# A change to a kernel

A Trainium2 kernel in raw Bass. Each change is traced through the code before it is run; then its result is given, and at the end why.

## The inputs

From the reference program:

~~~python
D_MODEL = 1024
BATCH = 1
SEQ = 256
DEPTH = 2
CHUNK = 64
N_A = DEPTH // 2
N_B = DEPTH - N_A
N_DENSE = (DEPTH + 1) // 2
N_MOE = DEPTH // 2
GMLP_CHUNK = 128
A_FFN = 6 * D_MODEL
A_HALF = A_FFN // 2
A_GROUPS = 8
A_GROUP_DIM = A_HALF // A_GROUPS
B_HEAD_DIM = 64
B_HEADS = D_MODEL // B_HEAD_DIM
Q_BLOCK = 128
D_FF = ((8 * D_MODEL // 3 + 255) // 256) * 256
N_EXPERTS = 8
TOP_K = 2
D_EXPERT = 7 * D_MODEL // 2
RMS_EPS = 1e-6
NEG_INF = -1e30
DEPTH_2 = 1
MIX_WIDTH = D_MODEL
ATT_HEADS = 8
ATT_HEAD_DIM = 64
ATT_W = ATT_HEADS * ATT_HEAD_DIM
ROPE_DIM = ATT_HEAD_DIM // 4
ROPE_THETA = 500000.0
MOBA_BLOCK = 256
MOBA_TOPK = 3
Q_BLOCK_2 = 64
MLSTM_HEADS = 4
MLSTM_QK_DIM = 64
MLSTM_V_DIM = 128
ML_QK_W = MLSTM_HEADS * MLSTM_QK_DIM
ML_V_W = MLSTM_HEADS * MLSTM_V_DIM
MLSTM_CHUNK = 64
D_FF_2 = 4 * D_MODEL
EPS = 1e-6
IN_SPLITS = (ATT_W, ATT_W, ATT_W, ML_QK_W, ML_QK_W, ML_V_W, ML_V_W, MLSTM_HEADS, MLSTM_HEADS)
_drawn_inputs = setup_inputs
def setup_inputs(seed=0):
    out = dict(first_inputs(seed))
    for name, value in second_inputs(seed + 1).items():
        if name != "x":
            out[name + "_2"] = value
    return out
def setup_inputs(seed=0):
    import zlib
    import numpy as np
    out = dict(_drawn_inputs(seed))
    spreads = {}
    factors = {'kv_norm_g': 8.0,
     'kv_b_f': 2.775,
     'k_norm_g': 2.831,
     'b_norm_g': 3.402,
     'q_norm_g': 8.0,
     'b_igate_2': 64.0,
     'g_mlstm_out_2': 66.917,
     'g_mix_post_2': 54.525,
     'g_mlp_pre_2': 55.826,
     'g_mlp_post_2': 84.64,
     'm_norm_g': 4.067}
    for name, (base, spread) in spreads.items():
        noise = np.random.default_rng([zlib.crc32(name.encode()), seed]).standard_normal(out[name].shape)
        drawn = base * np.exp(spread * noise) if base else spread * noise
        out[name] = __import__('jax').numpy.asarray(drawn.astype(out[name].dtype))
    for name, factor in factors.items():
        out[name] = (out[name] * factor).astype(out[name].dtype)
    return out
~~~

## The kernel

This version passes the check below. Parts that the changes do not touch are left out, as marked.

~~~python
from contextlib import ExitStack
import math
import numpy as np
import concourse.bass as bass
from concourse import mybir
ALU = mybir.AluOpType
ACT = mybir.ActivationFunctionType
F32 = mybir.dt.float32
I32 = mybir.dt.int32
U32 = mybir.dt.uint32
F32R = mybir.dt.float32r
AX_X = mybir.AxisListType.X
P = 128
S = 256
NT = S // P
D = 1024
KD = D // P
BANK = 512
SLAB = KD * BANK
# ... lines 20 to 37 left out
E = 8
# ... lines 39 to 56 left out
UNITS_OF = [(kind, s, part) for kind, s in ORDER for part in range(UP_PARTS if kind == "up" else DOWN_PARTS)]
UNIT = SLAB // 2
UNITS = len(UNITS_OF)
# ... lines 60 to 62 left out
LEAD = 2
# ... lines 64 to 76 left out
    at = 16 * s + 4 * q + kk
# ... lines 78 to 132 left out
        self.eng, self.sem, self.n, self.offset = eng, sem, 0, 0
# ... lines 134 to 137 left out
def build(nc, t, out):
    with ExitStack() as ctx:
        def sb(name, shape, dt=F32):
            return ctx.enter_context(nc.sbuf_tensor(name, shape, dt))
        def sem(name):
            return ctx.enter_context(nc.semaphore(name))
        arena_at = -(-nc.sbuf_base // 32) * 32
        ctx.enter_context(nc.sbuf_tensor("arena", [P, SLOTS * SLAB + NT * ROW + 32 * S + KD * S + 8], F32))
# ... lines 146 to 150 left out
        e_arrived = [place(half_ring, b * half_ring, f"e_arrived{b}", F32) for b in range(2)]
        e_low = [place(half_ring, b * half_ring, f"e_low{b}", F32R) for b in range(2)]
# ... lines 153 to 168 left out
        ident = sb("ident", [P, P])
# ... lines 170 to 190 left out
        G = [ctx.enter_context(nc.psum_tensor(f"G{i}", [P, BANK], F32)) for i in range(4)]
        SM = [ctx.enter_context(nc.psum_tensor(f"SM{i}", [P, BANK], F32)) for i in range(2)]
        T = [ctx.enter_context(nc.psum_tensor(f"T{i}", [P, BANK], F32)) for i in range(2)]
# ... lines 194 to 199 left out
        xT_lo = xT_lo_all[:, :].rearrange("p (k s) -> p k s", s=S)
# ... lines 201 to 246 left out
        h_ready = sem("h_ready")
# ... lines 248 to 288 left out
        def columns_phase(name):
            ph = Phase(name)
            ph.full, ph.done, ph.half_used = sem(f"{name}_full"), sem(f"{name}_done"), sem(f"{name}_half_used")
# ... lines 292 to 303 left out
        split_copied = sem("split_copied")
# ... lines 305 to 307 left out
        def consumed(eng, n):
# ... lines 309 to 315 left out
            elif u % 2:
                eng.wait_ge(ph.full, 2 * (u // 2 + 1))
# ... lines 318 to 393 left out
        class Attention:
            def __init__(self, name):
                self.full = sem(f"{name}_logits_full")
# ... lines 397 to 413 left out
        e_hi = sem("expert_hi")
        e_lo = sem("expert_lo")
# ... lines 416 to 422 left out
        y_lo_ready = sem("y_lo_ready")
# ... lines 424 to 437 left out
        y_hi = work_r[:, 0:D]
        routeT = work_r[:, 1024:1280]
        pick = work_all[:, 1280:1536].rearrange("p (c s) -> p c s", c=NT)
        y_lo = work_r[:, 1536:2560]
# ... lines 442 to 447 left out
        COLS = 2 * E + 1
# ... lines 449 to 467 left out
        b_out = t["b_w_out"][0].rearrange("(s k p) n -> s p k n", p=P, k=2)
        m_in = t["m_w_in"][0].rearrange("e (k p) (b n) -> e p k b n", p=P, b=2)
        m_out = t["m_w_out"][0].rearrange("e (s k p) n -> e s p k n", p=P, k=2)
        w_in2 = t["w_in_2"][0].rearrange("(k p) n -> p k n", p=P)
        w_out2 = t["w_out_2"][0].rearrange("(s k p) n -> s p k n", p=P, k=2)
# ... lines 473 to 478 stand in the diff
            nc.tensor.matmul(SM[1][:, n:2 * n], ones[:, :], x[:, 0, :], start=True, stop=False)
            return nc.tensor.matmul(SM[1][:, n:2 * n], upto[:, :], x[:, 1, :], start=False, stop=True)
        v_squared = sem("v_squared")
        gap_diff = sem("gap_diff")
        def log_sigmoid(dve, V, steps, z, w, dst, ez_ready, ez1_ready, ln_ready, logf_ready, n, z_ready):
# ... lines 484 to 487 left out
            V.scalar_tensor_tensor(out=dst, in0=z, scalar=0.0, in1=w, op0=ALU.min, op1=ALU.subtract).then_inc(logf_ready, 1)
# ... lines 489 to 494 left out
        def e_consumed(eng, it, n):
# ... lines 496 to 498 left out
            elif kind == "up":
                eng.wait_ge(up_full, it * UPS + (s + 1))
            elif n < UNITS - 1:
# ... lines 502 to 504 left out
        def e_raw(n, memory):
            at = n % RAW_E % SLOTS
            return memory[n % RAW_E // SLOTS][:, at * UNIT:(at + 1) * UNIT]
        def e_hi_unit(n):
            at = HI_PLACE[n % UNITS]
            return e_high[:, at * UNIT:(at + 1) * UNIT]
        def e_make_hi(act, it, n):
            act.wait_ge(e_landed[n % RAW_E // 2], it * (64 * (UNITS // RAW_E)) + 64 * (n // RAW_E + 1))
            if n >= max(HI_ROUNDS):
                e_consumed(act, it, max(m for m in range(n) if HI_PLACE[m % UNITS] == HI_PLACE[n % UNITS]))
            elif n >= LEAD:
# ... lines 516 to 525 stand in the diff
            elif p == 0:
                eng.wait_ge(y_full, it * 2)
            else:
                eng.wait_ge(down_used, it * (2 * DOWNS - 1))
        def second_head_copy(copy, mul, g, bank):
            if g < 12:
                dst = hT[0:HD, 2 * g:2 * g + 2, :]
                src = bank[0:HD, :].rearrange("p (h s) -> p h s", h=2)
# ... lines 534 to 536 left out
            return copy(hT[0:2, 2 * g:2 * g + 2, :], bank[0:2, :].rearrange("p (h s) -> p h s", h=2))
        block = ctx.enter_context(nc.Block())
        @block.sync
        def _(sp):
# ... lines 541 to 547 left out
            def load(n):
# ... lines 549 to 554 left out
                elif ph is fu:
# ... lines 556 to 558 left out
                else:
                    src, shift = qk_columns(s) if ph is qk else columns[ph.name]
                    sp.dma_start(at[:, 0:4 * w].rearrange("p (k n) -> p k n", k=4),
                                 src[:, 4 * half:4 * half + 4, shift + s * w:shift + (s + 1) * w]).then_inc(landed, 16)
                if ph is au and half == 0:
# ... lines 564 to 619 left out
            for b in range(4):
                at = slice(b % 2 * BANK, (b % 2 + 1) * BANK)
                sp.wait_ge(h_ready, 20 + b + 1)
# ... lines 623 to 625 left out
        def _(pool):
# ... lines 627 to 671 left out
            nc.gpsimd.memset(y_lo.bitcast(F32), 0.0).then_inc(y_lo_ready, 1)
            nc.gpsimd.memset(routeT.bitcast(F32), 0.0).then_inc(y_lo_ready, 1)
# ... lines 674 to 678 left out
            rounds = pool.value_load(rounds_i[0:1, 0:1], min_val=1, max_val=2)
            with pool.Fori(0, rounds * E) as it:
# ... lines 681 to 685 left out
            pool.wait_ge(pr.full, 2)
# ... lines 687 to 690 left out
        def _(act):
# ... lines 692 to 698 left out
            def odd_turn(tf, tc, g, copy):
                act.wait_ge(tf, g + 1)
                copy(T[1]).then_inc(tc[1], 1)
            def square(c, ready=None, junk=None):
                if ready is not None:
                    act.wait_ge(h_ready, ready)
                nc.scalar.activation(xn[:, c, :] if junk is None else junk, h[:, c, :], ACT.Square, accum_out=ss[:, c:c + 1]).then_inc(squares_ready, 1)
            def high_turn(tf, g, c, gc):
                for j in range(2):
                    act.wait_ge(tf, g + j + 1)
                    at = slice(c * P, (c + 1) * P)
                    if gc is None:
                        ins = nc.scalar.copy(xT_hi[:, 4 * j:4 * j + 4, at], T[j][:, :].rearrange("p (k s) -> p k s", k=4))
# ... lines 712 to 717 stand in the diff
                    make_both(make_high, act, after, 0)
                for c in range(NT):
                    high_turn(tf, base + 2 * c, c, gc)
                    square(c, ready + 2 * c + 2)
                    take_root(1)
            def scaled_high(c):
                for j in range(2):
                    act.wait_ge(scaled_ready, 2 * c + j + 1)
                    at = slice(c * P, (c + 1) * P)
                    nc.scalar.copy(xT_hi[:, 4 * j:4 * j + 4, at], x_scaled[:, 4 * j:4 * j + 4, at]).then_inc(split_copied, 1)
            base = 0
            act.wait_ge(consts_ready, 1)
            nc.scalar.mul(root[:, 0:1], ident[:, 0:1], 1.0)
# ... lines 731 to 739 left out
            def spatial_copies():
                act.wait_ge(turned, base + 2)
                for j in range(2):
                    nc.scalar.copy(wsT[:, j * BANK:(j + 1) * BANK], T[j][:, :]).then_inc(turned_copied[j], 1)
            def high_norm_copies(tf, base, gc):
                for j in range(4):
                    act.wait_ge(tf, base + j + 1)
                    if gc is None:
                        nc.scalar.copy(xT_hi_all[:, 2 * j * S:2 * (j + 1) * S], T[j % 2][:, :]).then_inc(split_copied, 1)
                        continue
                    for k in (2 * j, 2 * j + 1):
                        ins = nc.scalar.mul(xT_hi[:, k, :], T[j % 2][:, (k % 2) * S:(k % 2 + 1) * S], gains[:, gc + k:gc + k + 1])
                    ins.then_inc(split_copied, 1)
            def gelu_v(s, c):
                act.wait_ge(av.full, 2 * s + c + 1)
# ... lines 755 to 765 left out
            def hidden_high(tf, g, s, par, per, to=None):
                act.wait_ge(tf, g + 1)
                nc.scalar.copy((to or hT_hi)[:, s * per:(s + 1) * per, par * P:(par + 1) * P],
                               T[par][:, 0:per * P].rearrange("p (k s) -> p k s", k=per)).then_inc(split_copied, 1)
# ... lines 770 to 772 left out
            for s in range(au.slabs):
# ... lines 774 to 777 left out
                for c in range(NT):
                    n = 2 * s + c
                    act.wait_ge(au.full, n + 1)
# ... lines 781 to 789 left out
            def silu(s, c):
                n = 2 * s + c
                act.wait_ge(fu.full, n + 1)
# ... lines 793 to 815 left out
            def qk_copy(s, c):
                n = 2 * s + c
                what, half = QKVG[s], QKVG[:s].count(QKVG[s])
                act.wait_ge(qk.full, n + 1)
# ... lines 820 to 842 left out
            def step(u):
                w = u - 2
                if 0 <= w < 2 * HEADS:
# ... lines 846 to 850 left out
                    nc.scalar.copy(turned_p[:, w % 4, 0:nk], T[g % 2][:, 0:nk]).then_inc(turned_copied[g % 2], 1)
# ... lines 852 to 875 left out
            def gated_high(j):
                act.wait_ge(turned, base + j + 1)
                nc.scalar.copy(hT_hi[:, 2 * j:2 * j + 2, :], T[j % 2][:, :].rearrange("p (k s) -> p k s", k=2)).then_inc(split_copied, 1)
# ... lines 879 to 916 left out
            rounds = act.value_load(rounds_i[0:1, 0:1], min_val=1, max_val=2)
            with act.Fori(0, rounds * E) as it:
# ... lines 919 to 934 left out
                for b in range(2):
                    act.wait_ge(y_full, it * 2 + b + 1)
                    nc.scalar.copy(y_hi[:, b * BANK:(b + 1) * BANK], SM[b][:, :]).then_inc(y_hi_ready, 1)
# ... lines 938 to 942 left out
            def pr_copy(s, c):
                act.wait_ge(pr.full, 2 * s + c + 1)
# ... lines 945 to 952 left out
            def turn2_copies(at):
                what = TURNS2_AT.get(at - 1, ("",))
                if what[0] == "h":
# ... lines 956 to 959 left out
                    second_head_copy(nc.scalar.copy, nc.scalar.mul, what[2], T[g % 2]).then_inc(turned2_copied[g % 2], 1)
                elif what[0] == "att":
                    g = TURN2_NO[what]
                    act.wait_ge(turned2, pr_base + g + 1)
                    nc.scalar.copy(hT_hi[:, 0:4, what[1] * P:(what[1] + 1) * P],
                                   T[g % 2][:, :].rearrange("p (k s) -> p k s", k=4)).then_inc(split_copied, 1)
            def step2(u):
                w = u - 2
                if 0 <= w < UNITS2:
# ... lines 969 to 972 left out
                    nc.scalar.copy(turned_p[:, w % 4, 0:nk], T[g % 2][:, 0:nk]).then_inc(turned2_copied[g % 2], 1)
# ... lines 974 to 1009 left out
            def mixed_high(c):
# ... lines 1011 to 1015 left out
                ins.then_inc(split_copied, 1)
            def post_norm_squares(full, c):
                for b in (2 * c, 2 * c + 1):
                    act.wait_ge(down_full, full + b + 1)
# ... lines 1020 to 1040 left out
            def relu(s, c):
                n = 2 * s + c
                act.wait_ge(mu.full, n + 1)
# ... lines 1044 to 1061 left out
        def _(pe):
            def turn(tf, tc, g, blocks):
                if not isinstance(g, int) or g >= 2:
                    pe.wait_ge(tc[par(g)], half(g))
                at = 0
                for src in blocks:
                    k = src.shape[-1]
                    ins = nc.tensor.transpose(T[par(g)][0:k, at:at + P], src, ident[:, :])
                    at += P
                ins.then_inc(tf, 1)
# ... lines 1072 to 1084 left out
            def tile_turns(tf, tc, base, c, ready=None):
                for j in range(2):
                    if ready is not None:
                        pe.wait_ge(h_ready, ready + 2 * c + j + 1)
# ... lines 1089 to 1097 left out
            def split_ready(n):
                if early(n):
                    pe.wait_ge(e_lo, rounds * (E * UNITS) + (n - MOE_AFTER + 1))
                else:
                    pe.wait_ge(dense_lo, split_count(n))
            def split_first(ph, tc, base, other_tile, late=0):
                for c in range(NT):
                    for part in range(2):
# ... lines 1106 to 1115 left out
                        if part:
                            ins.then_inc(ph.full, 1)
# ... lines 1118 to 1121 left out
            def split_use(ph, s, between=None):
                for part in range(2):
# ... lines 1124 to 1126 left out
                    for c in range(NT):
# ... lines 1128 to 1135 left out
                        if part:
                            ins.then_inc(ph.full, 1)
# ... lines 1138 to 1181 left out
            def keep_busy(bank, n):
                for _ in range(n):
                    nc.tensor.transpose(bank[:, 0:P], ident[:, :], ident[:, :])
            pe.wait_ge(consts_ready, 1)
            pe.wait_ge(first_rows_landed, 16)
            nc.tensor.transpose(SM[0][:, 0:KD], gain_rows[0:KD, :], ident[0:KD, 0:KD]).then_inc(gains_turned, 1)
# ... lines 1188 to 1197 left out
            def first_slab():
                for part in range(2):
# ... lines 1200 to 1206 left out
                    ins.then_inc(av.full if part else raw_used, 1)
                    if part == 0:
                        second_tile()
                for part in range(2):
# ... lines 1211 to 1218 left out
                    ins.then_inc(av.full if part else av.half_used, 1)
# ... lines 1220 to 1225 left out
            nc.tensor.transpose(SM[0][:, 0:74], gain_rows[:, :], ident[0:74, 0:74]).then_inc(gains_turned, 1)
# ... lines 1227 to 1293 left out
            def step(u):
                if u < 2 * HEADS:
# ... lines 1296 to 1301 left out
                    nc.tensor.matmul(G[2 + u % 2][:, 0:nk], hT[0:AUG, HEADS + hd, q * P:(q + 1) * P], hT[0:AUG, hd, 0:nk],
                                     start=True, stop=True).then_inc(att1.full, 1)
# ... lines 1304 to 1325 left out
            for s in range(qk.slabs):
                for q in range(4):
# ... lines 1328 to 1335 left out
                    for kk in range(4):
# ... lines 1337 to 1340 left out
                        if kk == 3 and part:
                            ins.then_inc(qk.full, 1)
# ... lines 1343 to 1372 left out
            def router(c):
                for j in range(2):
                    pe.wait_ge(tc[j], base // 2 + c + 1)
                chunks(SM[c][:, 0:E], xT, c, w_router, E).then_inc(logits_full, 1)
            def later_turn(j):
                pe.wait_ge(h_ready, 8 + 2 + j + 1)
                turn(tf, tc, base + 2 + j, [h[:, 1, k * P:(k + 1) * P] for k in range(4 * j, 4 * j + 4)])
            later_turn(0)
            keep_busy(G[1], 4)
# ... lines 1382 to 1384 left out
            keep_busy(T[0], 8)
            base += 4
            pe.wait_ge(sel_ready, 1)
            nc.tensor.matmul(G[0][:, 0:E], upto[:, :], sel[:, 0, :], start=True, stop=True)
            nc.tensor.matmul(G[0][:, E:2 * E], ones[:, :], sel[:, 0, :], start=True, stop=False)
            pe.wait_ge(sel_ready, 2)
            nc.tensor.matmul(G[0][:, E:2 * E], upto[:, :], sel[:, 1, :], start=False, stop=True).then_inc(ranks_full, 1)
            nc.tensor.matmul(G[1][:, 0:E], ones[:, :], sel[:, 0, :], start=True, stop=False)
            nc.tensor.matmul(G[1][:, 0:E], ones[:, :], sel[:, 1, :], start=False, stop=True).then_inc(small_full, 1)
# ... lines 1394 to 1401 left out
            def next_tokens(it):
                pe.wait_ge(pick_ready, it + 2)
                pe.wait_ge(e_turned_lo, it * DOWNS + 2)
                for c in range(NT):
                    ins = nc.tensor.matmul(T[0][:, 0:1], pick[:, c, :], token[:, c:c + 1], start=(c == 0), stop=(c == NT - 1))
                ins.then_inc(index_full, 1)
            def turn_rows(it):
                pe.wait_ge(rows_landed, it * 16 + 16)
                for k in range(KD):
                    ins = nc.tensor.transpose(G[2 + k // 4][:, k % 4 * P:(k % 4 + 1) * P], xn[:, 0, k * P:(k + 1) * P], ident[:, :])
                    if k % 4 == 3:
# ... lines 1413 to 1422 stand in the diff
                    pe.wait_ge(pick_ready, it + 1)
                    blocks = [pick[:, c, :] for c in range(NT)]
                else:
                    if what == 3:
                        pe.wait_ge(index_ready, it + 1)
# ... lines 1428 to 1433 left out
                for n, src in enumerate(blocks):
                    ins = nc.tensor.transpose(T[g % 2][:, n * P:(n + 1) * P], src, ident[:, :])
                ins.then_inc(e_turned, 1)
            keep_busy(T[0], 5)
# ... lines 1438 to 1441 left out
            rounds = pe.value_load(rounds_i[0:1, 0:1], min_val=1, max_val=2)
            with pe.Fori(0, rounds * E) as it:
                for n, (kind, s, part) in enumerate(UNITS_OF):
                    w_hi, w_lo = e_hi_unit(n), e_raw(n, e_low)
                    if kind == "up":
# ... lines 1447 to 1450 left out
                        pe.wait_ge(e_lo, it * UNITS + (n + 1))
                        for kk in range(2):
                            k = 2 * part + kk
                            for b in range(2):
                                at = slice((2 * kk + b) * BANK, (2 * kk + b + 1) * BANK)
# ... lines 1456 to 1458 left out
                        if s == 0 and part == 1:
                            pe.wait_ge(y_lo_ready, it * 2 + 2)
                            scatter(0, scatter_full, SM)
                        if s == 0 and part == 3:
                            pe.wait_ge(scatter_added, it * 4 + 2)
                            scatter(1, scatter_full, SM)
# ... lines 1465 to 1473 left out
                    else:
# ... lines 1475 to 1481 left out
                        pe.wait_ge(e_lo, it * UNITS + (n + 1))
                        for kk in range(2):
                            k = 2 * part + kk
                            for b in range(2):
                                at = slice(kk * D + b * BANK, kk * D + (b + 1) * BANK)
                                ins = three_products(SM[b][:, :], e_hT_hi[:, s % 2, k * P:(k + 1) * P],
                                                     e_hT_lo[:, s % 2, k * P:(k + 1) * P], w_hi[:, at], w_lo[:, at],
                                                     s == 0 and k == 0, final and kk == 1)
                                if final and kk == 1:
# ... lines 1491 to 1503 stand in the diff
            def added_turns2(ready, base, c):
                tile_turns(tf, tc, base, c, ready)
            pr_base = base + 4
            def gate_sums():
                pe.wait_ge(logf_ready, 2)
                running_sums(pe, xn[:, 1, 576:576 + 8].rearrange("p (c n) -> p c n", c=NT), ML_H).then_inc(small_full, 1)
            def turns2_at(at):
                what, *which = TURNS2_AT.get(at, ("",))
                for n in which:
# ... lines 1513 to 1515 left out
                    elif n < 12:
# ... lines 1517 to 1526 left out
                    turn(tf, tc, pr_base + TURN2_NO[what, n], blocks)
            def step2(u):
                if u < UNITS2:
                    hd, q, nk = scores2(u)
                    bank = G[2 + u % 2]
# ... lines 1532 to 1538 left out
                    elif u >= 2:
                        pe.wait_ge(weights_ready, u - 2 * ATT_H - 1)
                    if u < 2 * ATT_H:
                        ins = nc.tensor.matmul(bank[:, 0:nk], hT[0:AUG, hd, q * P:(q + 1) * P], hT[0:AUG, ATT_H + hd, 0:nk],
                                               start=True, stop=True)
                    else:
                        nc.tensor.matmul(bank[:, 0:nk], hT[0:AUG, 24 + hd, q * P:(q + 1) * P], hT[0:AUG, 28 + hd, 0:nk],
                                         start=True, stop=True)
                        ins = nc.tensor.matmul(bank[:, S:S + nk], hT[0:AUG, 16 + hd, q * P:(q + 1) * P], hT[0:AUG, 20 + hd, 0:nk],
                                               start=True, stop=True)
                    ins.then_inc(att2.full, 1)
                w = u - 2
                if 0 <= w < UNITS2:
# ... lines 1552 to 1556 left out
                    turn(tf, tc, pr_base + TURN2_NO["p", w], [weights2(w, nk)[:, k * P:(k + 1) * P] for k in range(nk // P)])
                w = u - 3
                if 0 <= w < UNITS2:
# ... lines 1560 to 1568 left out
                    if w >= 2:
                        pe.wait_ge(att2.out_done, w - 1)
                    width, first = (HD, V2) if w < 2 * ATT_H else (ML_V, MV)
                    for k in range(nk // P):
                        ins = nc.tensor.matmul(SM[w % 2][:, 0:width], turned_p[:, w % 4, k * P:(k + 1) * P],
# ... lines 1574 to 1588 stand in the diff
                k = 4 * part + kk
                ins = three_products(G[c][:, :], xT_hi[:, k, c * P:(c + 1) * P], xT_lo[:, k, c * P:(c + 1) * P],
                                     w_hi[:, kk * BANK:(kk + 1) * BANK], w_lo[:, kk * BANK:(kk + 1) * BANK],
                                     k == 0, k == KD - 1)
                if kk == 3 and part:
                    ins.then_inc(pr.full, 1)
                elif kk == 3 and c:
# ... lines 1596 to 1599 left out
                if at == 3:
                    added_turns2(12, base, 1)
                elif 12 <= at < 16:
# ... lines 1603 to 1605 left out
                elif at == 28:
                    gate_sums()
            def mixed_products(u, c, kk, b):
                n = po.first + u
                k = 2 * u + kk
                at = slice(kk * D + b * BANK, kk * D + (b + 1) * BANK)
# ... lines 1612 to 1619 left out
            def mixed_unit(u, c, banks=range(2)):
                for b in banks:
# ... lines 1622 to 1666 left out
        def _(dve):
# ... lines 1668 to 1671 left out
            def even_turn(tf, tc, g, copy):
                dve.wait_ge(tf, g + 1)
                copy(T[0]).then_inc(tc[0], 1)
# ... lines 1675 to 1692 left out
                steps.then(V.tensor_scalar(near, near, -0.5, 1.5, ALU.mult, ALU.add))
                return V.tensor_tensor(r, r, near, ALU.mult)
            squared = [0]
            def norm_rstd(c):
                squared[0] += 1
# ... lines 1698 to 1716 stand in the diff
                for j in range(4):
                    dve.wait_ge(split_copied, high_parts[0] + j + 1)
                    if gc is None:
                        at = slice(2 * j * S, 2 * (j + 1) * S)
                        ins = V.tensor_tensor(xT_lo_all[:, at], T[j % 2][:, :], xT_hi_all[:, at].bitcast(F32), ALU.subtract)
                    else:
                        for k in (2 * j, 2 * j + 1):
                            ins = V.scalar_tensor_tensor(out=xT_lo[:, k, :], in0=T[j % 2][:, (k % 2) * S:(k % 2 + 1) * S],
                                                         scalar=gains[:, gc + k:gc + k + 1], in1=xT_hi[:, k, :].bitcast(F32),
                                                         op0=ALU.mult, op1=ALU.subtract)
                    ins.then_inc(tc[j % 2], 1)
                high_parts[0] += 4
            def sum_parts(tc, groups):
                for q in range(2):
                    dve.wait_ge(tc[q], groups // 2)
                V.tensor_tensor(xT_sum_all[:, :], xT_hi_all[:, :].bitcast(F32), xT_lo_all[:, :].bitcast(F32), ALU.add
                                ).then_inc(sum_ready, 1)
            def norm(tc, gc, add, after=None, ahead=False):
# ... lines 1735 to 1743 stand in the diff
                low_turn(tc, 1, gc)
                norm_rstd(1)
            def hidden_low(tc, s, par, per, to=None):
                high_parts[0] += 1
                dve.wait_ge(split_copied, high_parts[0])
                at = (slice(s * per, (s + 1) * per), slice(par * P, (par + 1) * P))
                src = T[par][:, 0:per * P].rearrange("p (k s) -> p k s", k=per)
                high = hT_hi[:, at[0], at[1]].bitcast(F32)
                dst = to if to is not None else hT_lo[:, at[0], at[1]]
                V.tensor_tensor(dst, src, high, ALU.subtract).then_inc(tc[par], 1)
# ... lines 1754 to 1756 left out
            def add_down(full, c):
                for b in (2 * c, 2 * c + 1):
                    dve.wait_ge(down_full, full + b + 1)
                    dst = h[:, c, (b % 2) * BANK:(b % 2 + 1) * BANK]
                    V.tensor_tensor(dst, dst, G[b][:, :], ALU.add).then_inc(h_ready, 1)
# ... lines 1762 to 1764 left out
            V.tensor_copy(gains[:, 0:KD], SM[0][:, 0:KD]).then_inc(gains_ready, 1)
            dve.wait_ge(gains_ready, 1)
            def scale_turn(c):
                for j in range(2):
                    dve.wait_ge(tf, 2 * c + j + 1)
                    V.tensor_tensor(x_scaled[:, 4 * j:4 * j + 4, c * P:(c + 1) * P], T[j][:, :].rearrange("p (k s) -> p k s", k=4),
                                    gains[:, 4 * j:4 * j + 4].rearrange("p (k s) -> p k s", s=1).to_broadcast([P, 4, P]),
                                    ALU.mult).then_inc(scaled_ready, 1)
            def scaled_low(c):
                for j in range(2):
                    high_parts[0] += 1
                    dve.wait_ge(split_copied, high_parts[0])
                    at = slice(c * P, (c + 1) * P)
                    V.tensor_tensor(xT_lo[:, 4 * j:4 * j + 4, at], x_scaled[:, 4 * j:4 * j + 4, at],
                                    xT_hi[:, 4 * j:4 * j + 4, at].bitcast(F32), ALU.subtract).then_inc(tc[j], 1)
# ... lines 1780 to 1787 left out
            dve.wait_ge(av.full, 1)
# ... lines 1789 to 1826 left out
            for s in range(au.slabs):
# ... lines 1828 to 1832 left out
                for c in range(NT):
# ... lines 1834 to 1839 left out
                    V.tensor_tensor(mixed, SM[c][:, 0:GDIM], at, ALU.mult).then_inc(mixed_read, 1)
# ... lines 1841 to 1926 left out
            def head_norms(p):
# ... lines 1928 to 1934 left out
                if p == 0:
                    dve.wait_ge(small_full, 2)
                    V.tensor_copy(cum, SM[1][:, 0:2 * HEADS]).then_inc(sums_copied, 1)
# ... lines 1938 to 1957 left out
            def step(u):
                if u < 2 * HEADS:
                    q = u % 2
                    nk = P * (q + 1)
                    dve.wait_ge(att1.full, u + 1)
# ... lines 1963 to 1966 left out
                if 0 <= w < 2 * HEADS:
# ... lines 1968 to 1971 left out
                    V.tensor_scalar(out_of(hd, q), SM[q][:, 0:HD], rinv[:, w:w + 1], 0.5, ALU.mult, ALU.mult).then_inc(att1.out_done, 1)
# ... lines 1973 to 2001 left out
            def gated_low2(j):
                high_parts[0] += 1
                dve.wait_ge(split_copied, high_parts[0])
                V.tensor_tensor(hT_hi[:, HEADS + 2 * j:HEADS + 2 * j + 2, :], T[j % 2][:, :].rearrange("p (k s) -> p k s", k=2),
                                hT_hi[:, 2 * j:2 * j + 2, :].bitcast(F32), ALU.subtract).then_inc(tc[j % 2], 1)
# ... lines 2007 to 2059 left out
            def e_turn(it, p):
# ... lines 2061 to 2063 left out
                V.tensor_tensor(e_hT_lo[:, p % 2, :], T[g % 2][:, :], e_hT_hi[:, p % 2, :].bitcast(F32), ALU.subtract
# ... lines 2065 to 2069 left out
            V.tensor_tensor(gap, top8[:, :, 1], top8[:, :, 0], ALU.subtract).then_inc(gap_diff, 1)
            dve.wait_ge(small_full, 3)
            steps.then(V.tensor_reduce(total, G[1][:, 0:E], AX_X, ALU.max))
            steps.then(V.tensor_scalar(roundsf, total, float(P), 1.0, ALU.is_gt, ALU.add))
            steps.then(V.tensor_copy(rounds_i[:, 0:1], roundsf))
            steps.then(V.tensor_scalar(roundsf, roundsf, float(E), -1.0, ALU.mult, ALU.add))
# ... lines 2076 to 2078 left out
            steps.then(V.tensor_scalar(rank[:, :, E:2 * E], rank[:, :, 0:E], float(-P), None, ALU.add))
# ... lines 2080 to 2083 left out
            steps.then(V.tensor_tensor(g1, g1, g2, ALU.subtract))
            for c in range(NT):
                steps.then(V.tensor_scalar(best[:, c, :], best[:, c, :], g1[:, c:c + 1], None, ALU.mult))
                steps.then(V.scalar_tensor_tensor(out=gate[:, c, 1:E + 1], in0=sel[:, c, :], scalar=g2[:, c:c + 1], in1=best[:, c, :],
                                                  op0=ALU.mult, op1=ALU.add))
            steps.then(V.tensor_copy(gate[:, :, E + 1:2 * E + 1], gate[:, :, 1:E + 1]))
            dve.wait_ge(rounds_ready, 1)
            rounds = dve.value_load(rounds_i[0:1, 0:1], min_val=1, max_val=2)
            with dve.Fori(0, rounds * E) as it:
                for n in range(0, UNITS, 2):
                    kind, s, part = UNITS_OF[n]
                    if (kind, s, part) == ("up", 4, 0):
# ... lines 2096 to 2102 stand in the diff
                    if kind == "up" and s == 0:
                        c = part // 2
                        for b in range(2):
                            dve.wait_ge(scatter_full, it * 4 + 2 * c + b + 1)
                            dst = h[:, c, b * BANK:(b + 1) * BANK]
                            V.scalar_tensor_tensor(out=dst, in0=SM[b][:, :], scalar=gate[:, c, bass.ds(it, 1)], in1=dst,
# ... lines 2109 to 2118 left out
                                        ).then_inc(up_read, 1)
                        if s == 2:
                            dve.wait_ge(e_turned, it * len(TURNS) + TURN_OF["route"] + 1)
                            make_pick(it + 1)
                for b in range(2):
# ... lines 2124 to 2132 stand in the diff
            tf, tc = turned2, turned2_copied
            base = 0
            norm(tc, GC["pre2"], last_added, ahead=True)
            base += 4
            pr_base = base
# ... lines 2138 to 2142 left out
            def gate_sums():
                dve.wait_ge(small_full, 4)
                for c in range(NT):
                    for to, at in ((gi, 0), (z2, ML_H)):
                        ins = V.scalar_tensor_tensor(out=to[:, c, :], in0=SM[0][:, 2 * ML_H * c + at:2 * ML_H * c + at + ML_H],
                                                     scalar=rstd[:, c:c + 1], in1=b_if[:, at:at + ML_H], op0=ALU.mult, op1=ALU.add)
                ins.then_inc(z_ready, 1)
            def gate_columns():
# ... lines 2151 to 2153 left out
                steps.then(V.tensor_copy(bsum, SM[1][:, 0:2 * ML_H]))
                V.tensor_scalar(minus_bsum, bsum, -1.0, None, ALU.mult)
                for c in range(NT):
                    B = bsum[:, ML_H * c:ML_H * (c + 1)].rearrange("p (h e) -> p h e", e=1)
                    V.tensor_copy(two[:, c, 0, :, 0:1], B)
                    ins = V.tensor_tensor(two[:, c, 1, :, 1:2], gi[:, c, :].rearrange("p (h e) -> p h e", e=1), B, ALU.subtract)
# ... lines 2160 to 2174 left out
            def turn2_copies(at):
                what = TURNS2_AT.get(at - 1, ("",))
                if what[0] == "h":
# ... lines 2178 to 2181 left out
                    second_head_copy(V.tensor_copy, lambda o, i_, s_: V.tensor_scalar(o, i_, s_, None, ALU.mult),
                                     what[1], T[g % 2]).then_inc(tc[g % 2], 1)
                elif what[0] == "att":
                    g, c = TURN2_NO[what], what[1]
                    high_parts[0] += 1
                    dve.wait_ge(split_copied, high_parts[0])
                    V.tensor_tensor(mixed_lo[:, 0:4, c * P:(c + 1) * P], T[g % 2][:, :].rearrange("p (k s) -> p k s", k=4),
                                    hT_hi[:, 0:4, c * P:(c + 1) * P].bitcast(F32), ALU.subtract).then_inc(tc[g % 2], 1)
            def step2(u):
                if u < UNITS2:
                    q, nk = scores2(u)[1:]
                    m = u - 2 * ATT_H
                    dve.wait_ge(att2.full, u + 1)
# ... lines 2195 to 2245 left out
            def mixed_low_half(c):
                g = TURN2_NO["hm", c]
                high_parts[0] += 1
                dve.wait_ge(split_copied, high_parts[0])
# ... lines 2250 to 2288 left out
            def post_norm(nth, gain, c):
# ... lines 2290 to 2306 left out
                for b in range(2):
                    dst = h[:, c, b * BANK:(b + 1) * BANK]
                    V.scalar_tensor_tensor(out=dst, in0=xn[:, c, b * BANK:(b + 1) * BANK], scalar=r, in1=dst,
                                           op0=ALU.mult, op1=ALU.add).then_inc(h_ready, 1)
# ... lines 2311 to 2353 left out
~~~

## The check

Each version is built for the chip and then run in the instruction-level simulator with its race detector on. The run must end, and the outputs must be finite and agree with the reference within bounds. A version can fail by a data race, a semaphore race, a deadlock, NaN or inf, wrong values, a read of memory that it has not written, or a refusal by the build. The simulator fills memory that was never written with NaN and refuses most reads of bytes that still belong to an earlier tile.

## Change 1, to the kernel above

~~~diff
--- before.py
+++ after.py
@@ -473,6 +473,9 @@
         w_up2 = t["w_up_2"][0].rearrange("(k p) n -> p k n", p=P)
         w_down2 = t["w_down_2"][0].rearrange("(s k p) n -> s p k n", p=P, k=2)
         last_scatter = sem("last_scatter")
+        chunk_high = sem("chunk_high")
+        chunk_low = sem("chunk_low")
+        first_turned = sem("first_turned")
         logits_full = sem("logits_full")
         def running_sums(pe, x, n):
             nc.tensor.matmul(SM[1][:, 0:n], upto[:, :], x[:, 0, :], start=True, stop=True)
@@ -516,10 +519,15 @@
                 act.wait_ge(down_used, it * (2 * DOWNS - 1))
                 act.wait_ge(y_full, it * 2)
             nc.scalar.copy(e_hi_unit(n), e_raw(n, e_arrived)).then_inc(e_hi, 1)
-        def e_make_lo(dve, it, n):
-            dve.wait_ge(e_hi, it * UNITS + (n + 1))
-            nc.vector.tensor_tensor(e_raw(n, e_low), e_raw(n, e_arrived), e_hi_unit(n).bitcast(F32), ALU.subtract
-                                    ).then_inc(e_lo, 1)
+        def e_make_lo(dve, it, n, halves=None):
+            if halves is None or 0 in halves:
+                dve.wait_ge(e_hi, it * UNITS + (n + 1))
+            for i in (0,) if halves is None else halves:
+                at = slice(0, UNIT) if halves is None else slice(i * UNIT // 2, (i + 1) * UNIT // 2)
+                ins = nc.vector.tensor_tensor(e_raw(n, e_low)[:, at], e_raw(n, e_arrived)[:, at], e_hi_unit(n)[:, at].bitcast(F32),
+                                              ALU.subtract)
+            if halves is None or 1 in halves:
+                ins.then_inc(e_lo, 1)
         def expert_hidden_free(eng, it, p):
             if p >= 2:
                 eng.wait_ge(down_used, it * (2 * DOWNS - 1) + 2 * (p - 1))
@@ -712,6 +720,8 @@
                     else:
                         for k in range(4 * j, 4 * j + 4):
                             ins = nc.scalar.mul(xT_hi[:, k, at], T[j][:, k % 4 * P:(k % 4 + 1) * P], gains[:, gc + k:gc + k + 1])
+                            if c == 0 and k < 3:
+                                ins.then_inc(chunk_high, 1)
                     ins.then_inc(split_copied, 1)
             def norm(ready, tf, base, gc, after=None):
                 if after is not None:
@@ -1413,10 +1423,12 @@
                         ins.then_inc(gather_full, 1)
             def scatter(c, full, banks):
                 for b in range(2):
-                    at = slice(b * BANK, (b + 1) * BANK)
-                    nc.tensor.matmul(banks[b][:, :], routeT[:, c * P:(c + 1) * P], y_hi[:, at], start=True, stop=False)
-                    nc.tensor.matmul(banks[b][:, :], routeT[:, c * P:(c + 1) * P], y_lo[:, at], start=False, stop=True
-                                     ).then_inc(full, 1)
+                    scatter_bank(c, b, full, banks[b])
+            def scatter_bank(c, b, full, bank):
+                at = slice(b * BANK, (b + 1) * BANK)
+                nc.tensor.matmul(bank[:, :], routeT[:, c * P:(c + 1) * P], y_hi[:, at], start=True, stop=False)
+                nc.tensor.matmul(bank[:, :], routeT[:, c * P:(c + 1) * P], y_lo[:, at], start=False, stop=True
+                                 ).then_inc(full, 1)
             def e_turn(it, what):
                 g = TURN_OF[what]
                 if what == "route":
@@ -1491,13 +1503,16 @@
                                     ins.then_inc(y_full, 1)
                         if not final:
                             ins.then_inc(down_used, 1)
-            keep_busy(G[1], 14)
+            keep_busy(G[1], 9)
             for b in range(2):
-                pe.wait_ge(y_lo_ready, rounds * (2 * E) + 2)
                 pe.wait_ge(gathered[b], rounds * (2 * E) + 2)
             pe.wait_ge(e_turned_hi, rounds * (E * len(TURNS)))
-            scatter(0, last_scatter, SM)
-            scatter(1, last_scatter, G[2:4])
+            for b in range(2):
+                pe.wait_ge(y_lo_ready, rounds * (2 * E) + (b + 1))
+                for c in range(NT):
+                    scatter_bank(c, b, last_scatter, (G[2 + b] if c else SM[b]))
+                if b == 0:
+                    keep_busy(G[1], 4)
             tf, tc = turned2, turned2_copied
             base = 0
             pe.wait_ge(e_turned_lo, rounds * (E * DOWNS))
@@ -1574,15 +1589,27 @@
                                                work[:, k, first + hd * width:first + (hd + 1) * width],
                                                start=(k == 0), stop=(k == nk // P - 1))
                     ins.then_inc(att2.out_full, 1)
-            added_turns2(12, base, 0)
+            for j in range(2):
+                pe.wait_ge(h_ready, 12 + j + 1)
+                turn(tf, tc, base + j, [h[:, 0, k * P:(k + 1) * P] for k in range(4 * j, 4 * j + 4)])
+                if j == 0:
+                    for k in range(4):
+                        ins = nc.tensor.transpose(G[1][:, k * P:(k + 1) * P], h[:, 0, k * P:(k + 1) * P], ident[:, :])
+                    ins.then_inc(first_turned, 1)
             for at in range(OUT_AT):
                 s, q, kk = at // 16, at // 4 % 4, at % 4
                 c, part = q // 2, q % 2
                 n = pr.first + 2 * s + part
                 w_hi, w_lo = high_place(n), low_place(n)
+                if at < 3:
+                    pe.wait_ge(chunk_low, at + 1)
+                elif at == 3:
+                    pe.wait_ge(tc[0], base // 2 + 1)
                 if kk == 0:
                     split_ready(n)
-                    if s == 0:
+                    if at == 0:
+                        pass
+                    elif s == 0:
                         pe.wait_ge(tc[part], base // 2 + c + 1)
                     elif part == 0:
                         pe.wait_ge(pr.done, 2 * (s - 1) + c + 1)
@@ -1698,19 +1725,31 @@
                 dve.wait_ge(squares_ready, squared[0])
                 tile_rstd(c).then_inc(rstd_ready, 1)
                 dve.wait_ge(rstd_ready, squared[0])
-            def low_turn(tc, c, gc):
+            def low_turn(tc, c, gc, between=None):
                 for j in range(2):
+                    if j and between is not None:
+                        between()
                     high_parts[0] += 1
-                    dve.wait_ge(split_copied, high_parts[0])
+                    if gc is None or c or j:
+                        dve.wait_ge(split_copied, high_parts[0])
                     at = slice(c * P, (c + 1) * P)
                     if gc is None:
                         ins = V.tensor_tensor(xT_lo[:, 4 * j:4 * j + 4, at], T[j][:, :].rearrange("p (k s) -> p k s", k=4),
                                               xT_hi[:, 4 * j:4 * j + 4, at].bitcast(F32), ALU.subtract)
                     else:
                         for k in range(4 * j, 4 * j + 4):
-                            ins = V.scalar_tensor_tensor(out=xT_lo[:, k, at], in0=T[j][:, k % 4 * P:(k % 4 + 1) * P],
+                            if c == 0 and k < 3:
+                                dve.wait_ge(chunk_high, k + 1)
+                            elif c == 0 and k == 3:
+                                dve.wait_ge(split_copied, high_parts[0])
+                            if c == 0 and k == 0:
+                                dve.wait_ge(first_turned, 1)
+                            bank = G[1] if c == 0 and j == 0 else T[j]
+                            ins = V.scalar_tensor_tensor(out=xT_lo[:, k, at], in0=bank[:, k % 4 * P:(k % 4 + 1) * P],
                                                          scalar=gains[:, gc + k:gc + k + 1], in1=xT_hi[:, k, at].bitcast(F32),
                                                          op0=ALU.mult, op1=ALU.subtract)
+                            if c == 0 and k < 3:
+                                ins.then_inc(chunk_low, 1)
                     ins.then_inc(tc[j], 1)
             high_parts = [0]
             def low_norm_copies(tc, gc):
@@ -1735,9 +1774,7 @@
                 if after is not None:
                     make_both(make_low, dve, after, 0)
                 add(0)
-                if ahead:
-                    add(1)
-                low_turn(tc, 0, gc)
+                low_turn(tc, 0, gc, (lambda: add(1)) if ahead else None)
                 norm_rstd(0)
                 if not ahead:
                     add(1)
@@ -2096,7 +2133,7 @@
                         dve.wait_ge(index_full, it + 1)
                         V.tensor_copy(token_of[:, :], T[0][:, 0:1]).then_inc(index_ready, 1)
                     for ahead in (n + LEAD, n + LEAD + 1):
-                        e_make_lo(dve, it, ahead)
+                        e_make_lo(dve, it, ahead, (0,) if ahead == UNITS + LEAD - 1 else None)
                         if (kind, s, ahead) == ("down", DOWNS - 2, n + LEAD):
                             e_turn(it, DOWNS - 1)
                             gather_copy(it + 1)
@@ -2124,9 +2161,11 @@
                     dve.wait_ge(y_hi_ready, it * 2 + b + 1)
                     at = slice(b * BANK, (b + 1) * BANK)
                     V.tensor_tensor(y_lo[:, at], SM[b][:, :], y_hi[:, at].bitcast(F32), ALU.subtract).then_inc(y_lo_ready, 1)
+                    if b == 0:
+                        e_make_lo(dve, it, UNITS + LEAD - 1, (1,))
             def last_added(c):
                 for b in range(2):
-                    dve.wait_ge(last_scatter, 2 * c + b + 1)
+                    dve.wait_ge(last_scatter, 2 * b + c + 1)
                     dst = h[:, c, b * BANK:(b + 1) * BANK]
                     V.scalar_tensor_tensor(out=dst, in0=(G[2 + b] if c else SM[b])[:, :], scalar=gate[:, c, bass.ds(rounds * E, 1)],
                                            in1=dst, op0=ALU.mult, op1=ALU.add).then_inc(h_ready, 1)
~~~

### Trace

1. Hunks in order.
   - Three new semaphores: `chunk_high`, `chunk_low`, `first_turned`.
   - `e_make_lo` gains `halves`; it touches the expert ring and `e_lo`.
   - ACT `high_turn` adds `chunk_high` increments for tile 0, k<3.
   - PE `scatter` is split into `scatter_bank`.
   - PE tail: 9 busy transposes in place of 14, last scatter in order b then c, `y_lo_ready` waited per half, 4 busy transposes between, on G[1].
   - PE added turns: tile 0 written inline, with a second copy of chunks 0 to 3 into G[1]; the projection loop waits per chunk.
   - DVE `low_turn`: reads G[1] for tile 0, j=0, increments `chunk_low`, and takes a `between` callback.
   - DVE `norm`: `add(1)` moves between the halves.
   - DVE expert loop: the last low unit is split around y_lo half 0. `last_added` uses `2 * b + c + 1`.

2. Does the split of `e_make_lo` keep its values and counts? At the last trip n = UNITS-2, so the second `ahead` is UNITS+LEAD-1 = UNITS+1, called with `(0,)`: it waits `e_hi`, does columns 0 to 1023 (UNIT = 8*512/2 = 2048) and makes no increment. After y_lo half 0 the call with `(1,)` does columns 1024 to 2047 and increments `e_lo`. One increment per unit remains, and the halves neither overlap nor leave a gap. Half 1 needs no new wait, since DVE already waited `e_hi` for that unit. The increment sits on the later instruction of DVE's strict FIFO, and the y_lo instruction between does not reorder it.

3. Can delaying that increment deadlock? It now comes after `dve.wait_ge(y_hi_ready, it * 2 + 1)`, which needs `y_full`. PE reaches `y_full` after `pe.wait_ge(e_lo, it * UNITS + (n + 1))` with n at most UNITS-1, a count of (it+1)*UNITS. Before the delayed increment, `e_lo` stands at (it+1)*UNITS+1. Enough; the delayed count is wanted only by unit 1 of the next trip, or after the last trip by an early dense unit. ACT's copy to y_hi waits `y_full` alone in the printed lines; its own unit loop is left out, but `e_make_hi` waits on landings and consumption, and no printed line of it waits on `e_lo`.

4. Is the last scatter ordered per half? `y_lo_ready` gets 2 from Pool's memsets and 2 per trip. With R = rounds*E trips, y_lo half 0 of the last trip brings it to 2+2(R-1)+1 = 2R+1, and half 1 to 2R+2. PE waits `rounds * (2 * E) + (b + 1)`: 2R+1, then 2R+2. Could other increments meet 2R+1? Pool's two are covered by PE's first-trip wait of 2, when no DVE increment can exist yet because y_full comes later; after that only DVE counts, in order. DVE's half 0 waited y_hi half 0, so y_hi[:, 0:512] is also complete.

5. Banks of that scatter. At b=0 it writes SM[0], whose readers are ACT's y_hi copy 0 and DVE's y_lo 0, both implied. SM[1] is still being read by DVE's half 1, and is written only at b=1 after 2R+2. G[2] and G[3] are written after both `gathered` waits, which remain ahead of the loop. `keep_busy(G[1], 4)` writes a bank that the earlier `keep_busy(G[1], 9)` already owned.

6. Count for `last_added`. Increments: (b0,c0)=1, (b0,c1)=2, (b1,c0)=3, (b1,c1)=4. Waits `2 * b + c + 1`: tile 0 waits 1 and 3, tile 1 waits 2 and 4. Each matches its bank, and `start=True` opens each bank's group afresh.

7. Inline tile-0 turns. `h_ready` 13 follows add(0) half 0, which is h columns 0 to 511, exactly chunks 0 to 3. `turn` with g=0 puts them in T[0], then four transposes put the same chunks in G[1] and the last carries `first_turned`. PE matmuls complete in order by the Trainium skill's TensorE page, so one increment covers four. The j=1 turn waits 14. Nothing in this needs add(1).

8. ACT and DVE on one bank? ACT reads T[0] chunk by chunk while DVE reads G[1]. The Trainium skill's PSUM page makes simultaneous reads by two engines in one bank and quadrant an error; the second copy puts them in different banks. For j=1 DVE waits `split_copied` before T[1], when ACT's four multiplies have finished. PE meanwhile writes G[0] (q=0, c=0). No shared bank.

9. Chunk handshake by hand. ACT k=0,1,2 increments `chunk_high` to 1,2,3; k=3 increments `split_copied`. DVE k waits `chunk_high` k+1, at k=3 `split_copied`; k=0 also waits `first_turned`. DVE increments `chunk_low` three times, then `tc[0]` after k=3. PE: at=0,1,2 wait `chunk_low` 1,2,3, at=3 waits `tc[0]` 1. Chunk k equals at there, since part is 0. The hi operand is covered through DVE's own wait on ACT. The skipped `tc[0]` wait at at=0 is replaced by these.

10. Reuse of T[0] and G[1]. `tc[0]` no longer follows a DVE read of T[0], but DVE waited `split_copied` at k=3, so ACT's read of T[0] is over before g=2 reuses it. G[1] is rewritten by the products at at=8 (q=2, c=1), after PE waited `tc[0]` at at=3, hence after DVE's last G[1] read.

11. Does moving `add(1)` close a cycle or expose a bank? DVE order: add(0), low half 0, add(1), low half 1. add(1) waits `last_scatter` 2 and 4, issued by PE earlier. At at=3 PE turns tile 1 on `h_ready` 15 and 16, which add(1) gives, and g=3 waits `tc[1]` from low half 1: no dependence back. PE may now run at=0 to 3 while add(1) still reads G[2], G[3]; the printed products there write only G[0]. Lines 1596 to 1599 are left out and could hold filler work on some bank; that stays unknown. ACT's square of tile 0 needs only `h_ready` 14.

12. Could another norm reach the hard-coded counts? Any earlier `high_turn` or `low_turn` with `gc` not None would increment `chunk_high` early and make DVE wait `first_turned` for ever. The printed call is `norm(tc, GC["pre2"], last_added, ahead=True)`; the other callers are left out. `high_norm_copies` carries its own `gc` path and is untouched. Printed lines show no second gained caller.

13. Legality. The new DVE read has one PSUM input and one SBUF input with an SBUF scalar, all from partition 0; the transposes write fp32 to PSUM, 512 columns, one bank. No SBUF is added, and three semaphores are.

14. Weighing: no printed line gives a fault. The riskiest access is DVE's read of G[1], closed by `dve.wait_ge(first_turned, 1)` before it and `pe.wait_ge(tc[0], base // 2 + 1)` before the overwrite. The remaining doubt is an unseen norm with a gain, which would deadlock, or unseen PE work on G[2] or G[3] early in the projection. The forecast is a pass.

Verdict before the run: it passes the check (chance of passing: 83 in 100).

### Result

The version passed the check.

## Why change 1 passed

A near version failed with a data race:

~~~text
PsumBankConflict: PSUM bank conflict (core 0): DVE READ(T0) and the earlier Activation READ(T0) both use PSUM bank 6, partitions 0-31, and nothing orders them: the earlier instruction is Activation instruction #950 and engine DVE is only synchronized with Activation instructions through #947.
Prior Instruction I-3100 : ACT Activation out=[dt.float32r@xT_hi_all_64_set+768:[[2048, 128], [1, 128]]] in=[dt.float32@T0_set+384:[[512, 128], [1, 128]], 0, dt.float32@gains_set+43:[[74, 128], [1, 1]], 0] func=ActivationFunctionType.Identity  update:S[split_copied]++1
[cut]
~~~

From that version to this one:

~~~diff
--- before.py
+++ after.py
@@ -476,4 +476,5 @@
         chunk_high = sem("chunk_high")
         chunk_low = sem("chunk_low")
+        first_turned = sem("first_turned")
         logits_full = sem("logits_full")
         def running_sums(pe, x, n):
@@ -1589,5 +1590,11 @@
                                                start=(k == 0), stop=(k == nk // P - 1))
                     ins.then_inc(att2.out_full, 1)
-            added_turns2(12, base, 0)
+            for j in range(2):
+                pe.wait_ge(h_ready, 12 + j + 1)
+                turn(tf, tc, base + j, [h[:, 0, k * P:(k + 1) * P] for k in range(4 * j, 4 * j + 4)])
+                if j == 0:
+                    for k in range(4):
+                        ins = nc.tensor.transpose(G[1][:, k * P:(k + 1) * P], h[:, 0, k * P:(k + 1) * P], ident[:, :])
+                    ins.then_inc(first_turned, 1)
             for at in range(OUT_AT):
                 s, q, kk = at // 16, at // 4 % 4, at % 4
@@ -1736,5 +1743,8 @@
                             elif c == 0 and k == 3:
                                 dve.wait_ge(split_copied, high_parts[0])
-                            ins = V.scalar_tensor_tensor(out=xT_lo[:, k, at], in0=T[j][:, k % 4 * P:(k % 4 + 1) * P],
+                            if c == 0 and k == 0:
+                                dve.wait_ge(first_turned, 1)
+                            bank = G[1] if c == 0 and j == 0 else T[j]
+                            ins = V.scalar_tensor_tensor(out=xT_lo[:, k, at], in0=bank[:, k % 4 * P:(k % 4 + 1) * P],
                                                          scalar=gains[:, gc + k:gc + k + 1], in1=xT_hi[:, k, at].bitcast(F32),
                                                          op0=ALU.mult, op1=ALU.subtract)
~~~

The change lets DVE subtract tile 0's chunks one by one while ACT is still multiplying later chunks of the same half. ACT reads T[0] in `nc.scalar.mul(xT_hi[:, k, at], T[j]...` and signals after each of k = 0, 1, 2 on `chunk_high`. A DVE read of T[0] released by `chunk_high` would therefore run beside ACT's next read of T[0].

The line that keeps this right is `bank = G[1] if c == 0 and j == 0 else T[j]`. PE writes a second copy of chunks 0 to 3 into G[1], and `dve.wait_ge(first_turned, 1)` orders DVE after it. For j = 1 DVE waits `split_copied` first, so ACT has finished with T[1].

The near version read `in0=T[j]`. Its message names `DVE READ(T0)` against ACT's read of `T0_set+384`, the k = 3 multiply that updates `split_copied`. DVE was synchronized only through #947, while that multiply is #950. Likely #947 is the k = 0 multiply, making the DVE reader the k = 0 subtraction. The deciding rule, two engines' reads of one bank and quadrant needing an order, comes from the message and from the Trainium skill's PSUM page, which counts reads against reads.

On a chip. No chip run of this version is shown, and a pass in the simulator leaves that open.

The trace in hindsight. The forecast was right. Step 8 decided it: it named the ACT and DVE reads of one bank and closed them with the G[1] copy and, for j = 1, with `split_copied`. Step 9's handshake counts hold: `chunk_high` and `chunk_low` reach 3, then `split_copied` and `tc[0]` cover k = 3. Step 4's 2R+1 and 2R+2 and step 6's 1 and 3, 2 and 4 recount correctly.

Steps 3, 11 and 12 rested partly on left-out lines: ACT's unit loop, lines 1596 to 1599, and other callers with a gain. The pass settles for this run that none deadlocks or conflicts with add(1)'s reads of G[2] and G[3]. Of the two doubts in step 14, neither appeared.

To carry over. When a handshake between two engines is made finer so that one starts while the other still reads the same PSUM tile, check that their reads fall in different banks or stay ordered, reads against reads included.
